# A change to a kernel

A Trainium2 kernel in raw Bass. Each change is traced through the code before it is run; then its result is given, and at the end why.

## The inputs

From the reference program:

~~~python
D_MODEL = 1024
BATCH = 1
SEQ = 512
DEPTH = 2
N_HEADS = 4
HEAD_DIM = 64
BR_WIDTH = N_HEADS * HEAD_DIM
N_BRANCH = 5
N_MEM = 256
ROPE_THETA = 10000.0
EPS = 1e-6
Q_BLOCK = 128
DSA_TOPK_MAX = 256
IDX_HEADS = 4
IDX_DIM = 32
KV_LATENT = 128
NSA_KV_DIM = 64
CMP_LEN = 32
CMP_STRIDE = 16
CMP_HIDDEN = 128
SLC_BLOCK = 64
SLC_TOPN = 16
WINDOW = 512
FORCE_SCORE = 1e4
N_IN = sum(n for _, n in IN_LAYOUT)
GRID_W = 64
CTX_LEN = 256
CONV_DIM = 512
CONV_WIDTH = 31
MLSTM_HEADS = 4
MLSTM_QK = 64
MLSTM_V = 128
MLSTM_CHUNK = 64
AB_SIZES = (CONV_DIM, CONV_DIM, MLSTM_HEADS * MLSTM_QK, MLSTM_HEADS * MLSTM_QK,
            MLSTM_HEADS * MLSTM_V, MLSTM_HEADS * MLSTM_V, 4 * MLSTM_HEADS)
AB_IN = sum(AB_SIZES)
AB_OUT = CONV_DIM + MLSTM_HEADS * MLSTM_V
MLA_HEADS = 16
MLA_Q_LORA = 512
MLA_KV_LORA = 256
MLA_NOPE = 64
MLA_ROPE = 32
MLA_V = 64
MLA_QK = MLA_NOPE + MLA_ROPE
MLA_IN = MLA_Q_LORA + MLA_KV_LORA + MLA_ROPE
ROPE_BASE = 10000.0
ATTN_BLOCK = 128
FFN_DIM = 2816
def setup_inputs(seed=0):
    out = dict(first_inputs(seed))
    for name, value in second_inputs(seed + 1).items():
        if name != "x":
            out[name + "_2"] = value
    return out
def setup_inputs(seed=0):
    import zlib
    import numpy as np
    out = dict(_drawn_inputs(seed))
    spreads = {}
    factors = {'norm_g': 3.399,
     'kv_norm': 8.0,
     'nsa_pe_k': 8.0,
     'nsa_pe_v': 3.702,
     'mem_norm': 8.0,
     'final_norm': 2.674,
     'ab_conv_b_2': 8.0,
     'ab_ln_g_2': 3.483,
     'ab_ln_b_2': 8.0,
     'ab_head_gain_2': 4.635,
     'mla_q_norm_2': 8.0,
     'mla_kv_norm_2': 7.474,
     'mla_q_gain_2': 8.0,
     'mla_k_gain_2': 8.0,
     'ffn_conv_b_2': 8.0}
    for name, (base, spread) in spreads.items():
        noise = np.random.default_rng([zlib.crc32(name.encode()), seed]).standard_normal(out[name].shape)
        drawn = base * np.exp(spread * noise) if base else spread * noise
        out[name] = jnp.asarray(drawn.astype(out[name].dtype))
    for name, factor in factors.items():
        out[name] = (out[name] * factor).astype(out[name].dtype)
    return out
~~~

## The kernel

This version passes the check below. Parts that the changes do not touch are left out, as marked.

~~~python
from collections import namedtuple
from contextlib import ExitStack
import numpy as np
import concourse.bass as bass
from concourse import mybir
F32 = mybir.dt.float32
F32R = mybir.dt.float32r
I32 = mybir.dt.int32
ALU = mybir.AluOpType
ACT = mybir.ActivationFunctionType
AX_X = mybir.AxisListType.X
P = 128
BANK = 512
# ... lines 14 to 16 left out
D_MODEL, SEQ, DEPTH, N_MEM, CTX = 1024, 512, 2, 256, 256
HEADS, HD = 4, 64
BR = HEADS * HD
N_BRANCH = 5
IDX_HEADS, IDX_DIM = 4, 32
# ... lines 22 to 27 left out
MLA_HEADS, MLA_Q_LORA, MLA_KV_LORA, MLA_NOPE, MLA_ROPE, MLA_V = 16, 512, 256, 64, 32, 64
# ... lines 29 to 31 left out
KT = D_MODEL // P
# ... lines 33 to 55 left out
        at = self.n
# ... lines 57 to 70 left out
        for at, n, what in self.parts:
# ... lines 72 to 79 left out
SLOT = 1024
NRAW = 5
# ... lines 82 to 84 left out
def rows_of(n, first=0):
    return first + np.arange(n * P).reshape(n, P)
# ... lines 87 to 91 left out
    def rearrange(self, *args, **kw):
        return Split(self.high.rearrange(*args, **kw), self.low.rearrange(*args, **kw))
# ... lines 94 to 100 left out
    def up(self, eng, key=None, by=1):
        who = self.g.who[id(eng)]
        self.count[who] = self.count.get(who, 0) + by
        if by == 1:
            self.g.newest[who] = (self.sem(who), self.count[who])
        if key is not None:
            self.g.made[self.name, key] = (who, self.count[who])
        return self.sem(who), by
    def at(self, key):
        if self.g.known is None:
            return self.g.unknown, 1
        who, n = self.g.known[self.name, key]
        return self.sem(who), n
class Slots:
    def __init__(self, g, n):
        self.g, self.n, self.i, self.owner, self.place, self.before = g, n, 0, {}, {}, {}
# ... lines 117 to 120 left out
    def free(self, key):
        before = self.before[key]
        return [self.g.event(before[0]).at(before[1])] if before else []
class Turn:
    def __init__(self, first, count):
        self.first, self.count, self.i = first, count, 0
    def next(self, n):
        if self.i + n > self.count:
            self.i = 0
        self.i += n
        return self.first + self.i - n
# ... lines 132 to 137 left out
class Graph:
# ... lines 139 to 153 left out
        self.turned, self.probs, self.cols, self.sigs = Slots(self, 4), Slots(self, 2), Slots(self, 3), Slots(self, 2)
# ... lines 155 to 161 left out
    def after(self, eng, *marks):
        who = self.who[id(eng)]
        own = [self.newest[who]] if who in self.newest and who not in ("tensor", "sync") else []
        out = []
        for sem, n in own + list(marks):
            if self.seen[who].get(sem.name, 0) < n:
                self.seen[who][sem.name] = n
                out.append((sem, n))
        return out
# ... lines 171 to 189 left out
    def sb(self, name, shape, stack=None, dt=F32):
        self.tile_names[name] = self.tile_names.get(name, 0) + 1
        if self.tile_names[name] > 1:
            name = f"{name}_{self.tile_names[name]}"
        stack = stack or self.ctx
        tile = stack.enter_context(self.nc.sbuf_tensor(name, shape, dt))
        stack.callback(self.back_to, self.top)
        self.top += -(-4 * int(np.prod(shape[1:])) // 32) * 32
        return tile
# ... lines 199 to 207 left out
    def claim(self, key, i, n=1):
        prior = {self.owner[b] for b in range(i, i + n)} - {None}
        self.place[key] = i
        for b in range(i, i + n):
            self.owner[b] = key
        for m in self.after(self.pe, *(self.event("drained").at(k) for k in sorted(prior, key=str))):
            self.pe.wait_ge(*m)
        return i
    def banks(self, i, n=1):
        return self.psum[:, i * BANK:(i + n) * BANK]
    def bank(self, key, n=1):
        return self.banks(self.place[key], n)
    def wide(self, key, lo=0, hi=None, m=P):
# ... lines 221 to 229 left out
class Weights:
# ... lines 231 to 235 left out
        self.chunks, self.pieces, self.splits, self.turn = [], [], [], {}
# ... lines 237 to 241 left out
    def piece(self, key, name, lead, rows, cols, split=False):
        g = self.g
        rows, cols = np.asarray(rows), np.asarray(cols)
        nk, n = rows.shape[0], len(cols)
        size = nk * n
        assert size <= SLOT
        if not self.chunks or self.chunks[-1][0] + size > SLOT or self.chunks[-1][1] != split:
            if split:
                self.turn[len(self.chunks)] = len(self.splits)
                self.splits.append(len(self.chunks))
            self.chunks.append([0, split])
        c = len(self.chunks) - 1
        at = self.chunks[c][0]
        self.chunks[c][0] += size
        self.pieces.append((c, at, name, lead, rows, cols))
        self.of.setdefault(key, c)
        part = lambda t: t[:, at:at + size].rearrange("p (k n) -> p k n", k=nk)
        if split:
            s = self.turn[c] % NSPLIT
            for m in g.after(g.pe, g.event("weights_low").at(c)):
                g.pe.wait_ge(*m)
            return Split(part(self.high[s]), part(self.low[s])), c
        for m in g.after(g.pe, self.loaded(c)):
            g.pe.wait_ge(*m)
        return part(self.raw[c % NRAW]), c
    def used(self, c, signal, key):
        self.freed[c] = (signal, key)
    def use_done(self, c):
        signal, key = self.freed[c]
        return self.g.event(signal).at(key)
    def round(self, key, ahead=AHEAD):
        g, act = self.g, self.g.act
        upto = min(self.of[key] + ahead, len(self.chunks) - 1)
        while self.rounded <= upto:
            c = self.rounded
            self.rounded += 1
            size, split = self.chunks[c]
            if not split:
                continue
            t = self.turn[c]
            free = [self.use_done(self.splits[t - NSPLIT])] if t >= NSPLIT else []
            for m in g.after(act, self.loaded(c), *free):
                act.wait_ge(*m)
            act.copy(self.high[t % NSPLIT][:, 0:size], self.raw[c % NRAW][:, 0:size]).then_inc(
                *g.event("weights_high").up(act, c))
# ... lines 287 to 300 left out
    def load(self, dram):
        g, sp = self.g, self.g.sp
        for c, (size, _) in enumerate(self.chunks):
            if c >= NRAW:
                before = c - NRAW
# ... lines 306 to 313 left out
        for c, at, name, lead, rows, cols in self.pieces:
# ... lines 315 to 320 left out
class Tall:
    def __init__(self, g, key, name, lead, nk, cols, split):
        self.g, self.half = g, (nk + 1) // 2
        whole = nk * len(cols) <= SLOT
        cuts = ((0, nk),) if whole else ((0, self.half), (self.half, nk))
        self.half = nk if whole else self.half
# ... lines 327 to 330 left out
    def used(self, signal, key):
        for _, c in self.parts:
            self.g.weights.used(c, signal, key)
class Norm:
    def __init__(self, key, x, nk, lo, hi, gain, out, sq, dim, shift=None, func=ACT.Identity, rounded=None,
                 added=False):
        self.added = added
        self.key, self.x, self.nk, self.lo, self.hi, self.gain = key, x, nk, lo, hi, gain
# ... lines 339 to 342 left out
    act, S = g.act, g.event
# ... lines 344 to 351 left out
    dve, S = g.dve, g.event
# ... lines 353 to 358 left out
    act, S = g.act, g.event
# ... lines 360 to 363 left out
    dve, S = g.dve, g.event
# ... lines 365 to 369 left out
    pe, S = g.pe, g.event
# ... lines 371 to 380 left out
def root_scalar(g, n):
    act, S = g.act, g.event
# ... lines 383 to 385 left out
    act.activation(r, g.bank(("sum", n.key), n.nb)[:, 0:n.n], ACT.Ln, bias=g.eps, scale=1.0 / n.dim).then_inc(
# ... lines 387 to 391 left out
    dve, S = g.dve, g.event
# ... lines 393 to 395 left out
    dve.tensor_scalar(t, total, 1.0 / n.dim, EPS, ALU.mult, ALU.add).then_inc(*S("drained").up(dve, ("sum", n.key)))
# ... lines 397 to 406 left out
    dve, S = g.dve, g.event
# ... lines 408 to 413 left out
    dve, S = g.dve, g.event
    o, part = n.rounded[k % 2][:, 0:n.n], n.out[:, k, n.lo:n.hi]
# ... lines 416 to 431 left out
def apply_scalar(g, *norms, rounds=()):
    act, S = g.act, g.event
    for k in range(norms[0].nk):
        for n in norms:
            for m in g.after(act, S("normed").at((n.key, k))):
                act.wait_ge(*m)
            if isinstance(n.out, Split):
                o, high = n.rounded[k % 2][:, 0:n.n], n.out[:, k, n.lo:n.hi].high
                if n.shift is None:
                    act.copy(high, o).then_inc(*S("normed_high").up(act, (n.key, k)))
                else:
                    act.activation(high, o, n.func, bias=n.shift(k)).then_inc(*S("normed_high").up(act, (n.key, k)))
            else:
                o = n.out[:, k, n.lo:n.hi]
                act.activation(o, o, n.func, bias=n.shift(k)).then_inc(*S("shifted").up(act, (n.key, k)))
# ... lines 447 to 452 left out
def project(g, key, turn, cols, lead, x, name="w_in", nk=KT, first=0, spans=((0, SEQ),), when=(), each=None):
# ... lines 454 to 466 left out
def values_tensor(g, key, turn, cols, lead, x, ntile=QT, name="w_in", nk=KT, when=()):
# ... lines 468 to 479 left out
def copy_scalar(g, key, out, src, scale=None, when=()):
# ... lines 481 to 483 left out
    if scale is None:
        act.copy(out, src).then_inc(*g.event("drained").up(act, key))
    else:
        act.activation(out, src, ACT.Copy, scale=scale).then_inc(*g.event("drained").up(act, key))
def copy_vector(g, key, out, src, when=()):
# ... lines 489 to 491 left out
    dve.tensor_copy(out, src).then_inc(*g.event("drained").up(dve, key))
# ... lines 493 to 496 left out
def pair_scalar(g, key, out, scale=1.0):
    act = g.act
    for part, o in head_halves(out):
# ... lines 500 to 503 left out
def pair_vector(g, key, out, scale=1.0):
    dve = g.dve
    for part, o in head_halves(out):
# ... lines 507 to 510 left out
def rope_tensor(g, key, turn, perm):
    pe, S = g.pe, g.event
    g.turned.take((key, "raw"), ("roped", key))
    g.turned.take((key, "tmp"), ("roped", key))
    i = g.claim((key, "partner"), turn.next(1))
    for m in g.after(pe, S("rope_copied").at(key)):
        pe.wait_ge(*m)
    mm(g, g.banks(i), perm, g.turned_at((key, "raw"))[:, :], True, True).then_inc(*S("partnered").up(pe, key))
def rope_scalar(g, key):
    act, S = g.act, g.event
    for m in g.after(act, S("projected").at(key), *g.turned.free((key, "raw"))):
        act.wait_ge(*m)
    act.copy(g.turned_at((key, "raw"))[:, :], g.bank(key)).then_inc(*S("rope_copied").up(act, key))
def rope_vector(g, key, out, tables):
    dve, S = g.dve, g.event
    raw, tmp = g.turned_at((key, "raw")), g.turned_at((key, "tmp"))
    cos, sin = tables
    for m in g.after(dve, S("rope_copied").at(key), S("cosine").at(1), *g.turned.free((key, "tmp"))):
        dve.wait_ge(*m)
    dve.tensor_tensor(tmp[:, :], g.bank(key), cos, ALU.mult).then_inc(*S("drained").up(dve, key))
# ... lines 531 to 534 left out
    for part, o in head_halves(out):
# ... lines 536 to 539 left out
    dve, S, t = g.dve, g.event, g.t
# ... lines 541 to 562 left out
        for part, src in ((c1, t.ang), (c2, t.red), (c3, t.red)):
# ... lines 564 to 582 left out
def tables_scalar(g):
    act, S, t = g.act, g.event, g.t
    for n in range(2):
        cos, sin = t.rope[n]
        for m in g.after(act, S("angles").at(("sine", n))):
            act.wait_ge(*m)
        act.activation(sin, t.red[:, :], ACT.Sin).then_inc(*S("sine").up(act, n))
# ... lines 590 to 651 stand in the diff
        g.sigs.take(key, ("drained", ("merge_product", l, b, d)))
    else:
        g.sigs.take(key, ("merged", (l, b, d)))
    project(g, key, turn, COL["merge"][b * D_MODEL + d * P:b * D_MODEL + (d + 1) * P], (l,), g.t.h)
def gate_scalar(g, l, b, d):
    act, S = g.act, g.event
    key = ("merge_gate", l, b, d)
# ... lines 659 to 670 left out
    dve, S = g.dve, g.event
    key, first = ("merge_product", l, b, d), b == BRANCH_ORDER[0]
# ... lines 673 to 683 left out
def queue_ada(g, eng, l):
    g.later[g.who[id(eng)]].items += [("ada", l, c) for c in range(ADA_STEPS + 1)]
# ... lines 686 to 698 left out
    at = len(items) - 2 * KT
    for k, place in enumerate(MEM_PLACES):
        items.insert(at + place + k, ("mem", l, k))
def fill_tensor(g, n=1):
    for kind, *at in g.later["tensor"].take(n):
        if kind == "ada":
            ada_tensor(g, *at, g.spare)
        elif kind == "fox":
            fox_step_tensor(g, *at, g.spare)
        elif kind == "mem":
            mem_step_tensor(g, *at, g.spare)
        elif kind == "gate":
            gate_tensor(g, *at, g.spare)
        elif kind == "product":
            product_tensor(g, *at, g.spare)
def fill_scalar(g, n=1):
    for kind, *at in g.later["scalar"].take(n):
        if kind == "ada":
            ada_scalar(g, *at)
        elif kind == "fox":
            fox_step_scalar(g, *at)
        elif kind == "mem":
            mem_step_scalar(g, *at)
        elif kind == "gate":
            gate_scalar(g, *at)
        elif kind == "split":
            split_scalar(g, *at)
        else:
            product_scalar(g, *at)
def fill_vector(g, n=1):
    for kind, *at in g.later["vector"].take(n):
        if kind == "ada":
            ada_vector(g, *at)
        elif kind == "fox":
            fox_step_vector(g, *at)
        elif kind == "mem":
            mem_step_vector(g, *at)
        elif kind == "split":
            split_vector(g, *at)
        elif kind == "product":
            product_vector(g, *at)
# ... lines 740 to 743 left out
Z_PER = 2
def gates_tensor(g, l, norm, turn):
    pe, S, per = g.pe, g.event, Z_PER
    for n, cols in enumerate(Z_COLS):
# ... lines 748 to 750 left out
        for part in range(KT // per):
            key = ("z", l, n, part)
            w, c = g.weights.piece(("z_part", l, n, part), "w_in", (l,), rows_of(per, part * per * P), cols, split=True)
            for t in range(QT):
                for k in range(per):
                    kk = part * per + k
# ... lines 757 to 768 left out
    act, S = g.act, g.event
    for n in range(len(Z_COLS)):
        for part in range(KT // Z_PER):
# ... lines 772 to 791 left out
    dve, S = g.dve, g.event
# ... lines 793 to 809 left out
    def __init__(self, key, keys, mask, keep, qt, which=None):
        self.key, self.heads, self.keys, self.mask, self.keep, self.qt = key, HEADS, keys, mask, keep, qt
# ... lines 812 to 816 left out
def softmax_tensor(g, units, q, keys_of, value_of, ready, extra=None, o_bank=5, opening=None):
    pe, S = g.pe, g.event
# ... lines 819 to 823 left out
        out, at = g.banks(i)[:, 0:u.keys], slice(u.qt * P, (u.qt + 1) * P)
        for m in g.after(pe, *ready):
            pe.wait_ge(*m)
        done = mm(g, out, q[:, h, at], keys_of(u, h), True, extra is None)
# ... lines 828 to 840 left out
    def weigh(u, h):
# ... lines 842 to 844 left out
        for m in g.after(pe, S("drained").at(("turned", u.key, h))):
# ... lines 846 to 850 left out
    for i in range(len(units) + 1):
        u = units[i] if i < len(units) else None
        before = units[i - 1] if i else None
# ... lines 854 to 877 left out
def turned_scalar(g, u, h):
    act, S, key = g.act, g.event, (u.key, h)
# ... lines 880 to 882 left out
    act.copy(g.turned_at(key)[0:u.w, 0:n], g.bank(("turned", u.key, h))[0:u.w, 0:n]).then_inc(
        *S("drained").up(act, ("turned", u.key, h)))
def turned_vector(g, u, h):
    dve, S, key = g.dve, g.event, (u.key, h)
# ... lines 887 to 889 left out
    dve.tensor_copy(g.turned_at(key)[0:u.w, 0:n], g.bank(("turned", u.key, h))[0:u.w, 0:n]).then_inc(
        *S("drained").up(dve, ("turned", u.key, h)))
def softmax_scalar(g, units, opening=None):
    act, S = g.act, g.event
# ... lines 894 to 901 left out
    for i in range(len(units) + 1):
        u = units[i] if i < len(units) else None
        before = units[i - 1] if i else None
# ... lines 905 to 914 left out
def softmax_vector(g, units, finish):
    dve, S = g.dve, g.event
# ... lines 917 to 923 left out
    def bias(u):
# ... lines 925 to 945 left out
    for i in range(len(units) + 1):
        u = units[i] if i < len(units) else None
        before = units[i - 1] if i else None
# ... lines 949 to 967 left out
    dve, S = g.dve, g.event
# ... lines 969 to 985 left out
    pe, S = g.pe, g.event
    key = ("turn_branch", l, b)
# ... lines 988 to 996 left out
    key = ("turn_branch", l, b)
# ... lines 998 to 1004 left out
    pe, S, t = g.pe, g.event, g.t.dsa
    h, key = g.t.h, lambda *a: ("dsa", l) + a
# ... lines 1007 to 1045 left out
def dsa_scalar(g, l, opening):
    act, S, t = g.act, g.event, g.t.dsa
    key = lambda *a: ("dsa", l) + a
# ... lines 1049 to 1062 left out
    for i in range(1, QT):
        m_keys = (i + 1) * P
        for hd in range(IDX_HEADS):
            before = S("indexed").at((l, i, hd - 2) if hd > 1 else (l, i - 1, IDX_HEADS - 2 + hd)) if hd > 1 or i > 1 else normed(g, n, 0)
# ... lines 1067 to 1075 left out
    dve, S, t = g.dve, g.event, g.t.dsa
    key = lambda *a: ("dsa", l) + a
# ... lines 1078 to 1123 left out
    key, h = lambda *a: ("fox", l) + a, g.t.h
# ... lines 1125 to 1131 left out
def fox_step_scalar(g, l, k):
    act, S, t = g.act, g.event, g.t.fox
    key = lambda *a: ("fox", l) + a
    if k == 0:
# ... lines 1136 to 1144 left out
        act.activation(t.g[:, :], t.g[:, :], ACT.Ln, bias=1.0).then_inc(*S("decay_log").up(act, l))
# ... lines 1146 to 1154 left out
    dve, S, t = g.dve, g.event, g.t.fox
    key = lambda *a: ("fox", l) + a
# ... lines 1157 to 1170 left out
def decays_vector(g, l):
    dve, S, t = g.dve, g.event, g.t.fox
# ... lines 1173 to 1177 left out
    ones_row = bass.AP(tensor=one.tensor, offset=one.offset, ap=[[one.ap[0][0], P], [0, SEQ]])
# ... lines 1179 to 1186 left out
    at = 2 * HEADS
# ... lines 1188 to 1192 left out
    S, t = g.event, g.t.fox
    key = lambda *a: ("fox", l) + a
# ... lines 1195 to 1202 left out
def sb_tensor(g, l, turn, opening):
    pe, S, t, h = g.pe, g.event, g.t.sb, g.t.h
    key = lambda *a: ("sb", l) + a
# ... lines 1206 to 1211 stand in the diff
    def scores(hd):
        j = hd // 2
        for b in range(QT):
            i = g.claim(key("z", hd, b), turn.next(1))
            for m in g.after(pe, *ready):
                pe.wait_ge(*m)
            mm(g, g.banks(i)[:, 0:SEQ - b * P], t.k[:, j, b * P:(b + 1) * P], t.q[:, hd, b * P:SEQ], True,
               True).then_inc(*S("scored").up(pe, key(hd, b)))
    def weights(hd):
        j, lk = hd // 2, t.lk[hd % 2]
        for b in range(QT):
            n = SEQ - b * P
            bank = g.banks(g.claim(key("w", hd, b), turn.next(1)))
# ... lines 1225 to 1232 left out
    def weigh(hd):
        wt = t.wt[hd % 2]
        i = g.claim(key("o", hd), turn.next(1))
        for m in g.after(pe, S("drained").at(key("w", hd, QT - 1))):
            pe.wait_ge(*m)
        for q in range(QT):
            for b in range(q + 1):
                done = mm(g, g.banks(i)[:, q * HD:(q + 1) * HD], wt[b][:, (q - b) * P:(q - b + 1) * P],
                          t.v[:, b, hd * HD:(hd + 1) * HD], b == 0, b == q)
        done.then_inc(*S("weighed").up(pe, key(hd)))
    scores(0)
    fill_tensor(g)
# ... lines 1245 to 1250 stand in the diff
def sb_scalar(g, l, opening):
    act, S, t = g.act, g.event, g.t.sb
    key = lambda *a: ("sb", l) + a
    for j in range(2):
# ... lines 1255 to 1260 stand in the diff
    def logs(hd):
        wt = t.wt[hd % 2]
        for b in range(QT):
# ... lines 1264 to 1268 left out
            act.activation(wt[b], wt[b], ACT.Ln, bias=1.0).then_inc(*S("stick_log").up(act, (l, hd, b)))
# ... lines 1270 to 1275 left out
            act.activation(wt[b], g.bank(k)[:, 0:SEQ - b * P], ACT.Exp).then_inc(*S("drained").up(act, k))
    logs(0)
    fill_scalar(g)
# ... lines 1279 to 1284 stand in the diff
    dve, S, t = g.dve, g.event, g.t.sb
# ... lines 1286 to 1291 stand in the diff
        for b in range(QT):
            k = key("z", hd, b)
            for m in g.after(dve, S("scored").at(key(hd, b)), *before):
# ... lines 1295 to 1320 left out
    kept(0)
    fill_vector(g)
    for hd in range(HEADS):
# ... lines 1324 to 1330 stand in the diff
    out = []
    for i in range(QT):
        at = slice(i * N_CMP, (i + 1) * N_CMP)
# ... lines 1334 to 1337 left out
def compress_tensor(g, l, which, turn):
    pe, S, t = g.pe, g.event, g.t.nsa
    key = ("nsa", l, "compress", which)
    rows = ((2 * np.arange(CMP_LEN // 2)[:, None] + np.arange(P)[None, :] // HD) * HD
            + np.arange(P)[None, :] % HD)
    half = CMP_LEN // 4
    pieces = [g.weights.piece((key, lo), "nsa_wc1_" + which, (l,), rows[lo:lo + half], np.arange(CMP_HIDDEN))
              for lo in (0, half)]
    i = g.claim(key, turn.next(1))
    for m in g.after(pe, S("blocks").at((l, which))):
        pe.wait_ge(*m)
    for j in range(CMP_LEN // 2):
        done = mm(g, g.banks(i)[:, 0:N_CMP], pieces[j // half][0][:, j % half, :], t.blocks[which][:, j, :],
                  j == 0, j == CMP_LEN // 2 - 1)
    done.then_inc(*S("projected").up(pe, key))
    for _, c in pieces:
        g.weights.used(c, "projected", key)
def compress_scalar(g, l, which):
    act, S, t = g.act, g.event, g.t.nsa
    key = ("nsa", l, "compress", which)
# ... lines 1358 to 1362 left out
def compress_vector(g, l, which):
    dve, S, t = g.dve, g.event, g.t.nsa
    x, pe_cols = t.twice["nsa_kc" if which == "k" else "nsa_vc"], g.small.pe[which][l]
    ready = [S("drained").at(("nsa", l, "nsa_vc"))] if which == "v" else []
    for i in range(2):
        src = bass.AP(tensor=x.tensor, offset=x[HD * i:HD * i + HD, i:i + 1].offset,
                      ap=[[x.ap[0][0], HD], [2, CMP_LEN // 2], [CMP_STRIDE, N_CMP]])
        p = pe_cols[HD * i:HD * i + HD, :]
        pe_b = bass.AP(tensor=p.tensor, offset=p.offset, ap=[[p.ap[0][0], HD], [1, CMP_LEN // 2], [0, N_CMP]])
# ... lines 1372 to 1375 left out
def nsa_tensor(g, l, turn, opening):
    pe, S, t, h = g.pe, g.event, g.t.nsa, g.t.h
    key = lambda *a: ("nsa", l) + a
# ... lines 1379 to 1391 left out
    for which in "kv":
        compress_tensor(g, l, which, turn)
        cols = np.tile(np.arange(HD), 2) if which == "k" else np.arange(HD)
        w, c = g.weights.piece(key("wc2", which), "nsa_wc2_" + which, (l,), rows_of(1), cols)
        i = g.claim(key("wc2", which), turn.next(1))
        for m in g.after(pe, S("drained").at(key("compress", which))):
            pe.wait_ge(*m)
        if which == "k":
            done = mm(g, g.banks(i)[:, 0:N_CMP], w[:, 0, :], t.hidden["k"], True, True)
        else:
            done = mm(g, g.banks(i)[0:N_CMP, 0:HD], t.hidden["v"], w[:, 0, :], True, True)
        done.then_inc(*S("projected").up(pe, key("wc2", which)))
        g.weights.used(c, "projected", key("wc2", which))
# ... lines 1405 to 1415 left out
    key = lambda *a: ("nsa", l) + a
# ... lines 1417 to 1433 left out
def nsa_vector(g, l):
    dve, S, t = g.dve, g.event, g.t.nsa
    key = lambda *a: ("nsa", l) + a
# ... lines 1437 to 1448 left out
    def finish(u):
# ... lines 1450 to 1454 left out
        for h in range(HEADS):
            y = t.acc[:, u.qt, h * HD:(h + 1) * HD]
            oh, ch = o[:, h * HD:(h + 1) * HD], t.coef[:, h:h + 1]
# ... lines 1458 to 1460 left out
            if u.which == 0:
                dve.tensor_scalar(y, oh, ch, None, ALU.mult).then_inc(*S("drained").up(dve, up))
            else:
                dve.scalar_tensor_tensor(y, oh, ch, y, ALU.mult, ALU.add).then_inc(*S("drained").up(dve, up))
# ... lines 1465 to 1478 left out
    key = lambda *a: ("mem", l) + a
# ... lines 1480 to 1491 left out
    act, S, t = g.act, g.event, g.t.mem
    key = lambda *a: ("mem", l) + a
# ... lines 1494 to 1515 left out
    dve, S, t = g.dve, g.event, g.t.mem
    key = lambda *a: ("mem", l) + a
# ... lines 1518 to 1529 left out
    S, t = g.event, g.t.mem
    key = lambda *a: ("mem", l) + a
# ... lines 1532 to 1542 left out
    S = g.event
# ... lines 1544 to 1548 left out
def split_scalar(g, l, k):
    act, S = g.act, g.event
    for m in g.after(act, S("merged").at((l, BRANCH_ORDER[-1], k))):
        act.wait_ge(*m)
    act.copy(g.t.merged_split.high[:, k, :], g.t.merged[:, k, :]).then_inc(*S("merged_high").up(act, (l, k)))
def split_vector(g, l, k):
    dve, S = g.dve, g.event
# ... lines 1556 to 1560 left out
    act, S, n, last = g.act, g.event, next_norm(g, l), l == DEPTH - 1
# ... lines 1562 to 1573 left out
    dve, S, n = g.dve, g.event, next_norm(g, l)
    for d in range(KT):
        key = ("merge_out", l, d)
# ... lines 1577 to 1593 left out
def first_norm(g, l):
    return Norm(("norm", l), g.t.x, KT, 0, SEQ, lambda k: g.small.norm_g[l][k], g.t.h, g.t.merged, D_MODEL,
                rounded=g.t.sig, added=l > 0)
def final_norm(g):
    return Norm("final_norm", g.t.x, KT, 0, SEQ, lambda k: g.small.final_norm[k], g.t.x, g.t.merged, D_MODEL,
# ... lines 1599 to 1603 left out
def first_tensor(g):
    pe, S = g.pe, g.event
    for m in g.after(pe, S("constants_in").at(2)):
        pe.wait_ge(*m)
    g.spare = Turn(*FIRST_FILL)
    for l in range(DEPTH):
        queue_ada(g, pe, l)
# ... lines 1611 to 1617 stand in the diff
            def opening(b=BRANCH_ORDER[i - 1]):
                turn_branch_tensor(g, l, b, g.spare)
                queue_branch(g, pe, l, b)
            {2: sb_tensor, 0: dsa_tensor, 1: fox_tensor, 3: nsa_tensor, 4: mem_tensor}[b](g, l, turn, opening)
            g.reach(pe, ("closed", l, i))
        fill_tensor(g, 3)
        turn_branch_tensor(g, l, 4, g.spare)
        queue_last(g, pe, l)
        fill_tensor(g, left(g, pe))
# ... lines 1627 to 1631 left out
def first_scalar(g):
    act, S = g.act, g.event
    for m in g.after(act, S("constants_in").at(2)):
        act.wait_ge(*m)
    for side in range(2):
        for m in g.after(act, S("zeroed").at("silu_c")):
            act.wait_ge(*m)
        act.activation(g.t.silu_c[:, :, side], g.t.c_cols[side], ACT.Silu).then_inc(*S("silu_c").up(act, side))
# ... lines 1640 to 1643 left out
    for l in range(DEPTH):
        queue_ada(g, act, l)
        n = first_norm(g, l)
        if not n.added:
# ... lines 1648 to 1654 stand in the diff
        g.reach(act, ("gates", l))
        for m in g.after(act, *g.all_at(("gates", l)), *([S("x_kept").at(0)] if l else [])):
            act.wait_ge(*m)
        for i, b in enumerate(BRANCH_ORDER):
# ... lines 1659 to 1666 left out
        fill_scalar(g, 3)
# ... lines 1668 to 1677 left out
        fill_scalar(g, left(g, act))
# ... lines 1679 to 1685 left out
def first_vector(g):
    dve, S = g.dve, g.event
# ... lines 1688 to 1693 left out
    for l in range(DEPTH):
        queue_ada(g, dve, l)
        n = first_norm(g, l)
        if not n.added:
# ... lines 1698 to 1704 stand in the diff
            dve.wait_ge(*m)
        for i, b in enumerate(BRANCH_ORDER):
            if b == 3:
# ... lines 1708 to 1714 left out
        fill_vector(g, 3)
        queue_last(g, dve, l)
        fill_vector(g, left(g, dve))
# ... lines 1718 to 1748 left out
def project_wide(g, key, turn, cols, name, lead, x, spans, each, nk=KT):
    pe = g.pe
    w, c = g.weights.piece(key, name, lead, rows_of(nk), cols, split=isinstance(x, Split))
    g.claim(key, turn.next(2), 2)
# ... lines 1753 to 1758 left out
    g.weights.used(c, "projected", key)
def project_group(g, key, keys, turn, cols, name, lead, x, spans, each, per=2):
# ... lines 1761 to 1763 left out
    for k in keys:
        g.claim(k, turn.next(2), 2)
    for part in range(KT // per):
        w, c = g.weights.piece((key, part), name, lead, rows_of(per, part * per * P), cols, split=True)
        for k in range(per):
            kk = part * per + k
            for i, out in enumerate(keys):
                for lo, hi in spans:
                    for m in g.after(pe, each(lo, kk)):
                        pe.wait_ge(*m)
                    done = mm(g, g.wide(out, lo, hi), w[:, k, i * width:(i + 1) * width], x[:, kk, lo:hi], kk == 0,
                              kk == KT - 1)
                if kk == KT - 1:
                    done.then_inc(*g.event("projected").up(pe, out))
        if part < KT // per - 1:
# ... lines 1779 to 1786 left out
def modulations(g, l, name, room, shift, scale, with_ctx=True, latent_first=False, added=False):
    t, out = g.t, []
    sides = ((1, t.xc, 0, CTX, room.sq_ctx, room.rounded_ctx), (0, t.x, CTX, SEQ, room.sq_lat, room.rounded))
    for side, x, at, n, sq, rounded in sides[0 if with_ctx else 1:]:
        out.append(Norm((name, l, side), x, KT, 0, n, lambda k, side=side: mod(g, l, scale, k, side),
                        room.h2[:, :, at:at + n], sq, D_MODEL, rounded=rounded, added=added,
                        shift=lambda k, side=side: mod(g, l, shift, k, side)))
# ... lines 1794 to 1815 left out
def residual_vector(g, key, l, which, d, with_ctx=True):
    dve, S = g.dve, g.event
# ... lines 1818 to 1830 left out
def conformer_tensor(g, l, norms, turn):
    pe, S, t = g.pe, g.event, g.t
# ... lines 1833 to 1851 left out
    for c in range(2):
# ... lines 1853 to 1855 left out
        for part in range(KT // half):
            w, ch = g.weights.piece(key("v_part", c, part), "ab_w_in_2", (0,), rows_of(half, part * half * P),
# ... lines 1858 to 1874 left out
def conformer_scalar(g, l):
# ... lines 1876 to 1887 left out
    def taken(name, j):
        k = key(name, j)
        g.weights.round(k)
        if name == "q":
            for i in range(2):
# ... lines 1893 to 1895 left out
                act.copy(t.ml_q[half, 2 * j + i, :], g.wide(k)[half, :]).then_inc(*S("drained").up(act, k))
# ... lines 1897 to 1902 left out
    def convolved(c):
        for m in g.after(act, S("convolved").at(c)):
            act.wait_ge(*m)
        act.copy(t.mixed[:, c, :], g.banks(6, 2)[:, BANK - CTX:BANK - CTX + TOK]).then_inc(
# ... lines 1907 to 1913 left out
    act.activation(e, e, ACT.Ln, bias=1.0).then_inc(*S("forget_log").up(act, 0))
# ... lines 1915 to 1934 left out
def conv_vector(g, c, j0):
    dve, S, t = g.dve, g.event, g.t
    cw = g.small.conv_w[c]
    if j0 == 0:
        before = ([S("drained").at(("conv", c - 1))] if c else [S("drained").at(k) for k in g.conv_before])
# ... lines 1940 to 2118 left out
def mlstm_scalar(g):
    act, S, t = g.act, g.event, g.t
    key = lambda *a: ("ml",) + a
    def exponentials(n):
# ... lines 2123 to 2125 left out
        for kb in range(TT):
# ... lines 2127 to 2129 left out
            act.activation(w[:, kb, kb * P:(kb + 1) * P], rd[:, kb, :], ACT.Exp, bias=u).then_inc(
                *S("drained").up(act, k))
            for a, b in seen_by(d, kb):
                for m in g.after(act):
                    act.wait_ge(*m)
                act.activation(w[:, kb, a * P:b * P], g.wide(k, a * P, b * P), ACT.Exp, bias=u).then_inc(
# ... lines 2136 to 2267 left out
def ab_out_scalar(g, l):
    act, S = g.act, g.event
    for k in range(KT):
        for m in g.after(act):
            act.wait_ge(*m)
        act.copy(g.t.mixed_split.high[:, k, :], g.t.mixed[:, k, :]).then_inc(*S("mixed_high").up(act, k))
# ... lines 2274 to 2292 left out
NQ, NKV = MLA_PER * MLA_QK, MLA_PER * (MLA_NOPE + MLA_V)
# ... lines 2294 to 2304 left out
def latents_tensor(g, l, norms, turn):
# ... lines 2306 to 2313 left out
    for part in range(KT // 2):
        w, c = g.weights.piece(("mla_first", part), "mla_w_in_2", (0,), rows_of(2, part * 2 * P), LATENT_COLS, split=True)
        for k in range(2):
            kk = part * 2 + k
# ... lines 2318 to 2403 left out
def up_tensor(g, turn):
    pe, S, t = g.pe, g.event, g.t
    nq, nk = mla_norms(g)
    for c in range(GROUPS):
        w, ch = g.weights.piece(("mla_ukv_w", c), "mla_w_ukv_2", (0,), rows_of(2), np.arange(c * NKV, (c + 1) * NKV))
# ... lines 2409 to 2430 left out
def up_scalar(g):
# ... lines 2432 to 2434 left out
    for c in range(GROUPS):
        for n in range(TT):
# ... lines 2437 to 2440 left out
            act.copy(t.kt[:, n, MLA_PER * c:MLA_PER * (c + 1), 0:MLA_NOPE], kv[:, :, 0:MLA_NOPE]).then_inc(
# ... lines 2442 to 2541 left out
def heads_tensor(g):
# ... lines 2543 to 2565 left out
    def turned(n):
# ... lines 2567 to 2575 left out
    def weigh(s):
# ... lines 2577 to 2589 left out
        for i in range(2):
            one = t.mla_cols[s % 4][:, 6 + i:7 + i]
            inverse = bass.AP(tensor=one.tensor, offset=one.offset, ap=[[one.ap[0][0], P], [0, MLA_V]])
            done = pe.matmul(g.banks(7)[MLA_V * i:MLA_V * (i + 1), P:2 * P], inverse, g.ident, start=True, stop=True,
                             tile_position=(0, MLA_V * i))
# ... lines 2595 to 2607 left out
def heads_scalar(g):
# ... lines 2609 to 2627 left out
    def inverse_rows(s):
# ... lines 2629 to 2631 left out
        act.copy(t.inverse_rows[s % 2][:, :], g.banks(7)[:, P:2 * P]).then_inc(*S("inverse_rows").up(act, s))
    def turned(n):
# ... lines 2634 to 2637 left out
        act.copy(t.mla_turned[2 * n % 6][:, :], g.bank(key)[:, 0:3 * P]).then_inc(*S("drained").up(act, key))
# ... lines 2639 to 2654 left out
def heads_vector(g):
# ... lines 2656 to 2672 left out
    def turned(n):
# ... lines 2674 to 2697 left out
def weighted_high_scalar(g, j):
# ... lines 2699 to 2701 left out
    act.copy(t.yt.high[:, j, :], t.mla_out[:, j, :]).then_inc(*S("mixed_high").up(act, ("mla", j)))
# ... lines 2703 to 2708 left out
def mla_out_tensor(g, l, turn):
    pe, S, t = g.pe, g.event, g.t
    for d in range(KT):
        key = ("mla_w_out", d)
        w, ch = g.weights.piece(key, "mla_w_out_2", (0,), rows_of(KT), np.arange(d * P, (d + 1) * P), split=True)
# ... lines 2714 to 2746 left out
def ffn_in_scalar(g, l, with_ctx):
    act, S, t = g.act, g.event, g.t
    n = TOK + GAP if with_ctx else SEQ
    for f in range(FT):
# ... lines 2751 to 2754 left out
        if with_ctx:
            for m in g.after(act, S("projected").at(k), S("zeroed").at(("ffn", l)), *freed):
                act.wait_ge(*m)
            act.copy(r[:, 1:1 + CTX], g.wide(k, 0, CTX)).then_inc(*S("ffn_row").up(act))
        for m in g.after(act, S("projected").at(k), S("zeroed").at(("ffn", l)), *freed):
            act.wait_ge(*m)
        act.copy(r[:, 1 + CTX + GAP:1 + TOK + GAP], g.wide(k, CTX, TOK)).then_inc(*S("ffn_row").up(act, (l, f)))
# ... lines 2762 to 2813 left out
def ffn_out_tensor(g, l, with_ctx):
    pe, S, t = g.pe, g.event, g.t
    for side, lo, hi in ffn_sides(with_ctx):
# ... lines 2817 to 2819 left out
        for f in range(FT):
            key = ("ffn_out_w", l, side, f)
            w, ch = g.weights.piece(key, "ffn_w_out_2", (l,), rows_of(1, f * P), np.arange(D_MODEL), split=True)
# ... lines 2823 to 2845 left out
def ffn_out_scalar(g, l, with_ctx):
# ... lines 2847 to 2849 left out
    def high(side, lo, n, f):
# ... lines 2851 to 2853 left out
        act.copy(t.ffn[l].part[i % NPART].high[:, 0:n], t.ffn[l].act[:, f, lo - lo0:lo - lo0 + n]).then_inc(
# ... lines 2855 to 3091 left out
def name_constants(at, common, first):
# ... lines 3093 to 3100 left out
    c.fox, c.sides = col(first, "fox", 2 * HEADS + 2), col(first, "sides", 2)
# ... lines 3102 to 3120 left out
def tiles(of, **more):
    return namedtuple("Tiles", list(of) + list(more))(*of.values(), *more.values())
def layout_first(g, at, t_common, first, st):
    t, sb = g.t, g.sb
# ... lines 3125 to 3131 stand in the diff
        t.pos, t.ang, t.turns, t.red = (sb(n, [P, SEQ], s1) for n in ("pos", "angle", "turns", "reduced"))
    with ExitStack() as s1:
        t.h = g.pair("h", [P, KT, SEQ], s1)
        t.gate = sb("gate", [P, N_BRANCH, QT * BR], s1)
# ... lines 3136 to 3138 left out
        t.turned = [sb(f"turned{i}", [P, SEQ], s1) for i in range(4)]
# ... lines 3140 to 3169 left out
def layout_norms(g, room, st, sq_ctx=None):
    room.sq_lat = g.sb("squares2", [P, KT, SEQ], st)
    room.sq_ctx = g.sb("squares_ctx", [P, KT, CTX], st) if sq_ctx is None else sq_ctx
    room.rounded = [g.sb(f"rounded{i}", [P, SEQ], st) for i in range(2)]
    room.rounded_ctx = [g.sb(f"rounded_ctx{i}", [P, CTX], st) for i in range(2)]
def layout_modulated(g, st, apart=0, sq_ctx=None):
    room = Names()
    room.h2 = g.pair("h2", [P, KT, TOK], st)
# ... lines 3178 to 3182 left out
def layout_ffn(g, with_ctx):
    room = Names()
    with ExitStack() as st:
        layout_norms(g, room, st)
    with ExitStack() as st:
        room.act = g.sb("ffn_act", [P, FT, TOK if with_ctx else SEQ], st)
# ... lines 3189 to 3191 left out
        room.part = [g.pair(f"act{i}", [P, SEQ], st) for i in range(NPART)]
    return room
def layout_second(g, at, second, st):
    t, sb = g.t, g.sb
    t.second, t.xc = g.sb_top("second", [P, second.n], st), g.sb_top("context", [P, KT, CTX], st)
# ... lines 3197 to 3272 left out
def gpsimd_program(g):
    g.pool.memset(g.t.silu_c[:, :, :], 0.0).then_inc(*g.event("zeroed").up(g.pool, "silu_c"))
# ... lines 3275 to 3336 left out
~~~

## The check

Each version is built for the chip and then run in the instruction-level simulator with its race detector on. The run must end, and the outputs must be finite and agree with the reference within bounds. A version can fail by a data race, a semaphore race, a deadlock, NaN or inf, wrong values, a read of memory that it has not written, or a refusal by the build. The simulator fills memory that was never written with NaN and refuses most reads of bytes that still belong to an earlier tile.

## Change 1, to the kernel above

~~~diff
--- before.py
+++ after.py
@@ -590,62 +590,62 @@
         for m in g.after(act, S("angles").at(("cosine", n))):
             act.wait_ge(*m)
         act.activation(cos, t.red[:, :], ACT.Sin).then_inc(*S("cosine").up(act, n))
-ADA_STEPS, ADA_HALVES, ADA_PARTS = 6, 2, KT * BANK // SLOT
-def ada_tensor(g, l, c, turn):
+ADA_STEPS, ADA_PARTS = 6 * D_MODEL // BANK, KT * BANK // SLOT
+def ada_tensor(g, l, n, turn):
     pe, S = g.pe, g.event
     per = BANK // P
-    if c > 0:
-        i = g.claim(("ada_columns", l, c - 1), turn.next(1))
-        for half in range(ADA_HALVES):
-            for m in g.after(pe, S("drained").at(("ada", l, c - 1, half))):
-                pe.wait_ge(*m)
-            for j in range(per):
-                at = 2 * (half * per + j)
-                done = pe.matmul(g.banks(i)[:, at:at + 2], g.t.ada_row[half][:, j * P:(j + 1) * P], g.c.sides,
-                                 start=True, stop=True)
-        done.then_inc(*S("ada_turned").up(pe, (l, c - 1)))
-    if c == ADA_STEPS:
+    if n > 0:
+        before = ("ada", l, n - 1)
+        i = g.claim(("ada_columns", l, n - 1), turn.next(1))
+        for m in g.after(pe, S("drained").at(before)):
+            pe.wait_ge(*m)
+        for j in range(per):
+            done = pe.matmul(g.banks(i)[:, 2 * j:2 * j + 2], g.t.ada_row[(n - 1) % 2][:, j * P:(j + 1) * P], g.c.sides,
+                             start=True, stop=True)
+        done.then_inc(*S("ada_turned").up(pe, (l, n - 1)))
+    if n == ADA_STEPS:
         return
     for m in g.after(pe, S("silu_c").at(1)):
         pe.wait_ge(*m)
-    for half in range(ADA_HALVES):
-        key = ("ada", l, c, half)
-        i = g.claim(key, turn.next(1))
-        for part in range(ADA_PARTS):
-            w, ch = g.weights.piece((key, part), "ada_w_2", (l,), rows_of(KT // ADA_PARTS, part * KT // ADA_PARTS * P),
-                                    c * D_MODEL + half * BANK + np.arange(BANK))
-            for k in range(KT // ADA_PARTS):
-                kk = part * KT // ADA_PARTS + k
-                at = 32 * (kk % per)
-                done = pe.matmul(g.banks(i)[at:at + 32, :], g.t.silu_c[:, kk, :], w[:, k, :], start=kk < per,
-                                 stop=kk >= KT - per, tile_position=(0, at))
-            done.then_inc(*S("projected").up(pe, (key, part)))
-            g.weights.used(ch, "projected", (key, part))
-def ada_scalar(g, l, c):
+    key = ("ada", l, n)
+    i = g.claim(key, turn.next(1))
+    for part in range(ADA_PARTS):
+        w, ch = g.weights.piece((key, part), "ada_w_2", (l,), rows_of(KT // ADA_PARTS, part * KT // ADA_PARTS * P),
+                                n * BANK + np.arange(BANK))
+        for k in range(KT // ADA_PARTS):
+            kk = part * KT // ADA_PARTS + k
+            at = 32 * (kk % per)
+            done = pe.matmul(g.banks(i)[at:at + 32, :], g.t.silu_c[:, kk, :], w[:, k, :], start=kk < per,
+                             stop=kk >= KT - per, tile_position=(0, at))
+        done.then_inc(*S("projected").up(pe, (key, part)))
+        g.weights.used(ch, "projected", (key, part))
+def ada_scalar(g, l, n):
     act, S = g.act, g.event
-    if c == ADA_STEPS:
+    if n == ADA_STEPS:
         return
-    turned = [S("ada_turned").at((l, c - 1))] if c else [S("ada_turned").at((l - 1, ADA_STEPS - 1))] if l else []
-    for half in range(ADA_HALVES):
-        key = ("ada", l, c, half)
-        for part in range(ADA_PARTS):
-            g.weights.round((key, part))
-        for m in g.after(act, S("projected").at((key, ADA_PARTS - 1)), *turned):
-            act.wait_ge(*m)
-        act.copy(g.t.ada_row[half][:, :], g.bank(key)).then_inc(*S("drained").up(act, key))
-def ada_vector(g, l, c):
+    if n >= 2:
+        turned = [S("ada_turned").at((l, n - 2))]
+    else:
+        turned = [S("ada_turned").at((l - 1, ADA_STEPS - 2 + n))] if l else []
+    key = ("ada", l, n)
+    for part in range(ADA_PARTS):
+        g.weights.round((key, part))
+    for m in g.after(act, S("projected").at((key, ADA_PARTS - 1)), *turned):
+        act.wait_ge(*m)
+    act.copy(g.t.ada_row[n % 2][:, :], g.bank(key)).then_inc(*S("drained").up(act, key))
+def ada_vector(g, l, n):
     dve, S = g.dve, g.event
-    if c == 0:
+    if n == 0:
         return
-    c -= 1
-    key = ("ada_columns", l, c)
-    b = g.t.ada_bias[l][:, c * KT:(c + 1) * KT]
-    bias = bass.AP(tensor=b.tensor, offset=b.offset, ap=[[b.ap[0][0], P], [1, KT], [0, 2]])
-    for m in g.after(dve, S("ada_turned").at((l, c))):
+    n -= 1
+    key, per = ("ada_columns", l, n), BANK // P
+    b = g.t.ada_bias[l][:, n * per:(n + 1) * per]
+    bias = bass.AP(tensor=b.tensor, offset=b.offset, ap=[[b.ap[0][0], P], [1, per], [0, 2]])
+    for m in g.after(dve, S("ada_turned").at((l, n))):
         dve.wait_ge(*m)
     dve.scalar_tensor_tensor(
-        g.t.mods[l][:, c * KT:(c + 1) * KT, :], g.bank(key)[:, 0:2 * KT].rearrange("p (j s) -> p j s", s=2),
-        1.0 if c in (1, 4) else 0.0, bias, ALU.add, ALU.add).then_inc(*S("drained").up(dve, key))
+        g.t.mods[l][:, n * per:(n + 1) * per, :], g.bank(key)[:, 0:2 * per].rearrange("p (j s) -> p j s", s=2),
+        1.0 if n // 2 in (1, 4) else 0.0, bias, ALU.add, ALU.add).then_inc(*S("drained").up(dve, key))
 def gate_tensor(g, l, b, d, turn):
     key = ("merge_gate", l, b, d)
     if b == BRANCH_ORDER[0]:
@@ -1206,6 +1206,8 @@
     for j in range(2):
         for n in "qk":
             project(g, key(n, j), turn, COL["sb_" + n][j * P:(j + 1) * P], (l,), h)
+        if j == 0:
+            fill_tensor(g)
     values_tensor(g, key("v"), turn, COL["sb_v"], (l,), h)
     ready = [S("zeroed").at("queries"), S("drained").at(key("v"))]
     ready += [S("drained").at(key(n, j)) for n in "qk" for j in range(2)]
@@ -1245,6 +1247,7 @@
     for hd in range(HEADS):
         if hd + 1 < HEADS:
             scores(hd + 1)
+        fill_tensor(g)
         weights(hd)
         fill_tensor(g)
         weigh(hd)
@@ -1255,6 +1258,8 @@
         g.weights.round(key("q", j))
         pair_scalar(g, key("q", j), pair_of(t.q, j), SCALE)
         g.weights.round(key("k", j))
+        if j == 0:
+            fill_scalar(g)
     g.weights.round(key("v"))
     copy_scalar(g, key("v"), t.v[:, :, :].rearrange("p t c -> p (t c)"), g.bank(key("v"), 2))
     act.preload_act_table_set("natural_log_exp_and_others")
@@ -1279,6 +1284,7 @@
     for hd in range(HEADS):
         if hd + 1 < HEADS:
             logs(hd + 1)
+        fill_scalar(g)
         weights(hd)
         fill_scalar(g)
 def sb_vector(g, l):
@@ -1286,6 +1292,8 @@
     key = lambda *a: ("sb", l) + a
     for j in range(2):
         pair_vector(g, key("k", j), t.k[:, j, :])
+        if j == 0:
+            fill_vector(g)
     def negated(hd):
         lk, wt = t.lk[hd % 2], t.wt[hd % 2]
         before = [S("weighed").at(key(hd - 2))] if hd > 1 else []
@@ -1324,7 +1332,7 @@
         if hd + 1 < HEADS:
             negated(hd + 1)
             kept(hd + 1)
-        fill_vector(g)
+        fill_vector(g, 2)
         gated(hd)
 NSA_SETS = ("nsa_kc", "nsa_vc", "nsa_ks", "nsa_kw")
 def nsa_units(g, l):
@@ -1611,7 +1619,7 @@
         wide, turn = Turn(0, 8), Turn(*FIRST_MAIN)
         n = first_norm(g, l)
         sums_tensor(g, n, wide)
-        fill_tensor(g)
+        fill_tensor(g, 2)
         gates_tensor(g, l, n, wide)
         g.reach(pe, ("gates", l))
         for i, b in enumerate(BRANCH_ORDER):
@@ -1648,7 +1656,7 @@
             squares_scalar(g, n, [])
         root_scalar(g, n)
         apply_scalar(g, n, rounds=[("z_part", l, 0, part) for part in range(KT // Z_PER)])
-        fill_scalar(g)
+        fill_scalar(g, 2)
         if l:
             act.dma_start(g.dram.x_kept, g.t.x[:, :, :]).then_inc(*S("x_kept").up(act, 0, 16))
         gates_scalar(g, l)
@@ -1698,7 +1706,7 @@
             squares_vector(g, n, [])
         root_vector(g, n)
         apply_vector(g, n)
-        fill_vector(g)
+        fill_vector(g, 2)
         gates_vector(g, l)
         g.reach(dve, ("gates", l))
         for m in g.after(dve, *g.all_at(("gates", l)), *([S("x_kept").at(0)] if l else [])):
@@ -3125,7 +3133,7 @@
     t.first = sb("first", [P, first.n], st)
     rope = [sb(n, [P, SEQ], st) for n in ("cos64", "sin64", "cos32", "sin32")]
     t.rope = [(rope[0][:, :], rope[1][:, :]), (rope[2][:, :], rope[3][:, :])]
-    t.silu_c, t.ada_row = sb("silu_c", [P, KT, 32], st), [sb(f"ada_row{i}", [P, BANK], st) for i in range(ADA_HALVES)]
+    t.silu_c, t.ada_row = sb("silu_c", [P, KT, 32], st), [sb(f"ada_row{i}", [P, BANK], st) for i in range(2)]
     t.q_even, t.q_odd = sb("queries_even", [P, HEADS, SEQ], st), sb("queries_odd", [P, HEADS, SEQ], st)
     with ExitStack() as s1:
         t.pos_i = sb("pos_i", [P, SEQ], s1, I32)
~~~

### Trace

1. The hunks in order.
 - Ada functions: `ADA_STEPS` goes from 6 to 6*1024/512 = 12, and `ADA_PARTS` stays 8*512/1024 = 4. A step is now one 512-column row in one bank, instead of two halves. It touches `ada_row[n % 2]`, bank keys `("ada", l, n)` and `("ada_columns", l, n)`, events `projected`, `drained`, `ada_turned`, and `mods[l]` in slices of 4 columns.
 - `sb_tensor`: one fill after j = 0, and one before each `weights(hd)`.
 - `sb_scalar`: the same two places. `sb_vector`: one fill after j = 0, and `fill_vector(g, 2)` per head.
 - `first_tensor`, `first_scalar`, `first_vector`: the opening fill takes 2 items instead of 1.
 - `layout_first`: `ada_row` is still two tiles of [128, 512].

2. Fill counts. The queue per layer is `range(ADA_STEPS + 1)`, now 13 items where there were 7. The added takes on the tensor queue are 1 (opening) + 1 (j = 0) + 4 (heads) = 6. Scalar adds 1 + 1 + 4 = 6, and vector adds 1 + 1 + 4 = 6. So 13 - 7 = 6 is covered on all three, and the position of later items is kept.

3. Column arithmetic. Old step c and half h covered columns `c * D_MODEL + half * BANK`; new n covers `n * BANK`, with n = 2c + h. The bias slice is `n*4:(n+1)*4`: for n = 0 columns 0 to 3, n = 5 columns 20 to 23, n = 11 columns 44 to 47, out of 48. The constant 1.0 applies when `n // 2 in (1, 4)`, that is n = 2, 3, 8, 9, the same columns as c = 1 and 4. The bank is read at `[:, 0:8]`, which four matmuls of 2 columns write. Values agree.

4. Does `ada_row` get overwritten too early? ACT step n writes `ada_row[n % 2]`; the last reader is the turn of n - 2, and `turned = [S("ada_turned").at((l, n - 2))]` orders it. For l = 1, n = 0 waits for (0, 10) and n = 1 for (0, 11), the same parities. The PE turn of n - 1 waits for `drained` of `("ada", l, n - 1)`. This suspicion closes on those waits.

5. The vector operands: `scalar_tensor_tensor` reads one PSUM tensor and one SBUF tensor. The Trainium skill's PSUM page allows a VectorE instruction at most one tensor input from PSUM, so that is legal. The output and both inputs are shaped [128, 4, 2].

6. Now the doubled opening fill. Can PE run two items before ACT reaches its own fill? The PE order at l = 0 is `sums_tensor`, then `fill_tensor(g, 2)`, then `gates_tensor`. Before the change the opening item was c = 0, which took no `if c > 0` branch: both halves waited only for `silu_c`, loaded weights and bank claims, and not for an ACT copy of that same item. Now item n = 1 opens with `for m in g.after(pe, S("drained").at(before)): pe.wait_ge(*m)`, with `before = ("ada", 0, 0)`. Only then come its weight pieces and matmuls. So PE's second item depends on ACT having executed `act.copy(g.t.ada_row[0]...)` of item 0.

7. Where is that copy on ACT? In `fill_scalar(g, 2)`, which follows `apply_scalar(g, n, rounds=[("z_part", l, 0, part) for part in range(KT // Z_PER)])`. ACT's waits are in program order, so everything `apply_scalar` waits for must occur before the copy. The lines that call the rounding inside it are left out (447 to 452), but the argument `rounds` names the four `z_part` keys, parts 0 to 3 of n = 0, and the body printed so far uses it nowhere else.

8. What does rounding those keys wait for? `round` runs `while self.rounded <= upto`, and for each split chunk waits on `self.loaded(c)`. Chunks are numbered in PE order. Let ada item 0 begin at chunk i. Each ada piece is 2*512 = 1024 elements, exactly `SLOT`, and so fills a chunk:
 - item 0: chunks i to i+3;
 - item 1: chunks i+4 to i+7;
 - z pieces (`split=True`, so a new chunk): from i+8.
 With a Z width above 256, each z part takes its own chunk, so part 1 is i+9. With a width of 256 two parts share one, and part 2 is i+9. The widths are not printed, and `AHEAD` only pushes the limit further.

9. What does loading i+9 need? In `load`, `if c >= NRAW: before = c - NRAW` with `NRAW = 5`, so i+9 goes into the raw slot of chunk i+4. The lines of the wait itself are left out, but `freed[c]` holds what they have to wait for: `g.weights.used(ch, "projected", (key, part))`, the projection of ada item 1, part 0. Reusing the slot without it would be a race on a tile PE still has to read.

10. Close the ring with real chunks:
 - ACT, in `apply_scalar`, waits for chunk i+9 to be loaded.
 - The sync queue holds chunk i+9 until chunk i+4 has been used.
 - PE uses i+4 only after `drained` of `("ada", 0, 0)`.
 - ACT signals that only in `fill_scalar`, after `apply_scalar`.
 Chunk i+8 goes into the slot of i+3, which item 0 frees, so the first rounding passes, and the second cannot. The Trainium skill's page on hangs names an unsatisfiable set of semaphore waits as a usual cause.

11. Can another order break the ring? `after` leaves out a wait only if PE has already waited for that value or more on the same semaphore. Before layer 0's opening PE has passed `sums_tensor`, whose waits concern the squares of the norm, and ACT's share of these precedes the ACT copy in ACT's program; none implies the later `drained`. Bank choice does not matter either: the wait in step 6 stands apart from `claim`. In the old version i to i+7 were all consumed by c = 0 without ACT's copy, so i+9's slot was freed and no ring existed.

12. The remaining places, briefly. In `sb` the j = 0 fill follows q0 and k0 on both PE and ACT, and rounding of q1 there looks past unsplit ada chunks; whether PE banks or `AHEAD` are tight cannot be formed from the printed lines. In the head loop PE fills before `weights(hd)`, and ACT fills after `logs(hd + 1)` and before `weights(hd)`, matching. `sb_vector` fills twice before `gated(hd)`, while PE's second fill sits after `weights(hd)`; whether the bank claims there need `gated` is not shown.

13. Weighing. Values and buffer reuse hold up. The ring in step 10 is met first, in the opening of layer 0, and does not depend on timing. It rests on the unprinted rounding call in `apply_scalar` and on the free wait of `load`, both of which the printed arguments call for. The expected outcome is that tensor, scalar and sync queues wait for each other for ever.

Verdict before the run: it deadlocks (chance of passing: 7 in 100).

### Result

The version deadlocked.

~~~text
DeadlockException: Deadlock detected!
simulate(): machine quiescent with 44 timeline(s) still parked — deadlock:
  core 0 I-16809: parked on SemWait { wait: SyncWait { sync_type: semaphore, id: 151, ant_name: Some("normed_high_scalar"), wait_mode: sem_ge_imm, wait_value: Some(3), wait_reg: None }, receive_overhead_ns: 7 }
  core 0 I-24038: parked on SemWait { wait: SyncWait { sync_type: semaphore, id: 112, ant_name: Some("weights_in_slot4_sync"), wait_mode: sem_ge_imm, wait_value: Some(32), wait_reg: None }, receive_overhead_ns: 8 }
  core 0 I-29719: parked on SemWait { wait: SyncWait { sync_type: semaphore, id: 138, ant_name: Some("weights_high_scalar"), wait_mode: sem_ge_imm, wait_value: Some(2), wait_reg: None }, receive_overhead_ns: 35 }
  core 0 I-31265: parked on SemWait { wait: SyncWait { sync_type: semaphore, id: 106, ant_name: Some("projected_tensor"), wait_mode: sem_ge_imm, wait_value: Some(5), wait_reg: None }, receive_overhead_ns: 0 }
  core 0 I-80: parked on SemWait { wait: SyncWait { sync_type: semaphore, id: 110, ant_name: Some("drained_scalar"), wait_mode: sem_ge_imm, wait_value: Some(1), wait_reg: None }, receive_overhead_ns: 29 }
[cut]
~~~

## Trying a fix

Step 10 found this ring. `weights_in_slot4_sync` >= 32 is the second load of slot 4, chunk 9. `projected_tensor` >= 5 is the likely use of chunk 4, item 1 part 0. `drained_scalar` >= 1 is its wait for item 0's copy. A repair must keep item 1 behind that copy.

~~~diff
--- before.py
+++ after.py
@@ -1620,6 +1620,7 @@
         n = first_norm(g, l)
         sums_tensor(g, n, wide)
-        fill_tensor(g, 2)
+        fill_tensor(g)
         gates_tensor(g, l, n, wide)
+        fill_tensor(g)
         g.reach(pe, ("gates", l))
         for i, b in enumerate(BRANCH_ORDER):
@@ -1657,8 +1658,9 @@
         root_scalar(g, n)
         apply_scalar(g, n, rounds=[("z_part", l, 0, part) for part in range(KT // Z_PER)])
-        fill_scalar(g, 2)
+        fill_scalar(g)
         if l:
             act.dma_start(g.dram.x_kept, g.t.x[:, :, :]).then_inc(*S("x_kept").up(act, 0, 16))
         gates_scalar(g, l)
+        fill_scalar(g)
         g.reach(act, ("gates", l))
         for m in g.after(act, *g.all_at(("gates", l)), *([S("x_kept").at(0)] if l else [])):
@@ -1707,6 +1709,7 @@
         root_vector(g, n)
         apply_vector(g, n)
-        fill_vector(g, 2)
+        fill_vector(g)
         gates_vector(g, l)
+        fill_vector(g)
         g.reach(dve, ("gates", l))
         for m in g.after(dve, *g.all_at(("gates", l)), *([S("x_kept").at(0)] if l else [])):
~~~

Item 0 alone precedes the z pieces and needs no scalar copy, so every chunk that `apply_scalar` rounds can load. Item 1 follows the gates on all three engines, after item 0's copy, and each queue still takes 13 items. The new risks are the shifted chunk order, rounding ahead into the first branch, and claims of spare banks that the z sums used; their drains come before the new fills. Left-out lines keep some doubt. Chance of passing: 84 in 100.

The patched version passed the check.

The run confirms that the patch cures the fault in the simulator; it was not run on a chip. The 13 items and the two-tile scheme stay; what is given up is item 1 ahead of the gates. "A repair must keep item 1 behind that copy" is too strict: only item 1's column turn reads the copied row, and `S("drained").at(before)` already orders it. Its projections read `silu_c` and the weights, not that row. Another repair to try would move the copy ahead of the rounding. That the spare banks' drains precede the new fills rests on left-out lines.

## Why change 1 failed

The rule comes from the code: a wait must not depend on an instruction that stands later in the queue it blocks. Before the change, the opening item waited for no ACT copy of its own layer's ada rows, so PE freed every raw slot ahead of the z pieces by itself.

These are semaphore waits in the program, so a chip would hang too (not run); the hang page names unsatisfiable waits as a cause.

The trace in hindsight. The forecast was right. Steps 6 to 10 decided it, and they hold. Steps 7 and 9 rested on the left-out rounding call and load wait; the parked semaphores bear both out. Step 8 left the z width open, and the ring closes with either width. Step 11's claim about `sums_tensor` rested on unseen lines, and the parked wait for the first `drained` agrees. Step 12's doubts about the head loop are settled in the simulator only: the patched version keeps those fills.

To carry over. When work is split into finer queue items, check whether an added early item waits on another engine's share of the previous one, and whether that engine first waits for a load whose ring slot only the new item can free.
